# A change to a kernel

A Trainium2 kernel in Tile. Each change is traced through the code before it is run; then its result is given, and at the end why.

## The inputs

From the reference program:

~~~python
D_MODEL = 1024
BATCH = 1
SEQ = 256
DEPTH = 2
HEAD_DIM = 64
HGRN_WIDTH = D_MODEL // 4
HGRN_HEADS = HGRN_WIDTH // HEAD_DIM
HGRN_KEY_DIM = HEAD_DIM
HGRN_VAL_DIM = HEAD_DIM
HGRN_KEY_WIDTH = HGRN_HEADS * HGRN_KEY_DIM
HGRN_CHUNK = 64
ATTN_WIDTH = 3 * D_MODEL // 8
ATTN_HEADS = ATTN_WIDTH // HEAD_DIM
DILATED_PAIRS = ((128, 1), (512, 4), (2048, 16))
ATTN_BLOCK = 128
NUM_BUCKETS = 32
MAX_DISTANCE = 2048
SSM_WIDTH = D_MODEL - HGRN_WIDTH - ATTN_WIDTH
SSM_HEADS = SSM_WIDTH // HEAD_DIM
SSM_GROUPS = 2
SSM_STATE = 128
SSM_CONV = 4
SSM_CHUNK = 64
SSM_CONV_CH = SSM_WIDTH + 2 * SSM_GROUPS * SSM_STATE
MIX_WIDTH = HGRN_WIDTH + ATTN_WIDTH + SSM_WIDTH
IN_SIZES = (HGRN_KEY_WIDTH, HGRN_KEY_WIDTH, HGRN_WIDTH, HGRN_WIDTH, ATTN_WIDTH, ATTN_WIDTH, ATTN_WIDTH, SSM_WIDTH, SSM_CONV_CH, SSM_HEADS)
IN_COLS = 2 * HGRN_KEY_WIDTH + 2 * HGRN_WIDTH + 3 * ATTN_WIDTH + SSM_WIDTH + SSM_CONV_CH + SSM_HEADS
PEER_HEADS = 8
PEER_NKEYS = 128
PEER_DKEY = 128
def setup_inputs(seed=0):
    out = dict(first_inputs(seed))
    for name, value in second_inputs(seed + 1).items():
        if name != "x":
            out[name + "_2"] = value
    return out
def setup_inputs(seed=0):
    import zlib
    import numpy as np
    out = dict(_drawn_inputs(seed))
    spreads = {}
    factors = {'hgrn_norm_w': 6.446,
     'q_norm_w': 8.0,
     'k_norm_w': 8.0,
     'rel_bias': 3.554,
     'ssm_d': 5.503,
     'ssm_norm_w': 3.073,
     'ffn_norm_w': 8.0,
     'peer_w_query': 2.682,
     'peer_sub_keys': 2.692,
     'peer_down': 2.978,
     'peer_up': 2.681,
     'norm_mix_2': 4.598,
     'norm_ffn_2': 2.954,
     'norm_final_2': 8.21,
     'rg_conv_b_2': 3.059,
     'rg_b_a_2': 29.031,
     'rg_b_x_2': 22.028,
     'nsa_b_gate_2': 64.0,
     'nsa_pe_k_2': 64.0,
     'nsa_pe_v_2': 64.0}
    for name, (base, spread) in spreads.items():
        noise = np.random.default_rng([zlib.crc32(name.encode()), seed]).standard_normal(out[name].shape)
        drawn = base * np.exp(spread * noise) if base else spread * noise
        out[name] = jnp.asarray(drawn.astype(out[name].dtype))
    for name, factor in factors.items():
        out[name] = (out[name] * factor).astype(out[name].dtype)
    return out
~~~

## The kernel

This version passes the check below. Parts that the changes do not touch are left out, as marked.

~~~python
import math
from contextlib import ExitStack, nullcontext
import numpy as np
import concourse.bass as bass
import concourse.tile as tile
from concourse import mybir
from concourse._compat import with_exitstack
F32 = mybir.dt.float32
F32R = mybir.dt.float32r
F16 = mybir.dt.float16
I32 = mybir.dt.int32
U32 = mybir.dt.uint32
AF = mybir.ActivationFunctionType
OP = mybir.AluOpType
AX = mybir.AxisListType
PSUM = bass.MemoryType.PSUM
DRAM = bass.MemoryType.DRAM
P = 128
S = 256
D = 1024
DEPTH = 2
KC = D // P
NT = S // P
# ... lines 24 to 27 left out
GATE_UNIT = 32768.0
AQK, HI, AV, HG, SZ = slice(0, 768), slice(768, 1024), slice(1024, 1408), slice(1408, 1664), slice(1664, 2048)
RG_C = 8.0
NSA_HEADS = 16
NSA_CMP = 15
_COLS = {}
# ... lines 34 to 43 left out
def _consts():
    f = np.float32
    c = {}
    c["ident"] = np.eye(P, dtype=f)
# ... lines 48 to 55 left out
    add = np.full(384, NEG, f)
    use = ok & (count > 0)
    add[use] = np.log(count[use].astype(f))
    c["bucket_onehot"] = onehot
    c["rel_add"] = np.broadcast_to(add, (6, 384)).copy()
# ... lines 61 to 63 left out
    for i, lev in enumerate(HGRN_LEVELS_SMALL):
# ... lines 65 to 68 left out
    c["tree_mask"] = m.reshape(P, 192)
    tri = np.where(np.arange(P)[None, :] >= np.arange(P)[:, None], 0.0, NEG).astype(f)
    c["tri"] = np.concatenate([tri, np.zeros((P, P), f)], axis=1)
    c["upto"] = (np.arange(P)[:, None] <= np.arange(S)[None, :]).astype(f)
    dist = P + np.arange(P)[:, None] - np.arange(S)[None, :]
    c["alibi"] = np.where(dist >= 0, -dist, NEG).astype(f)
    slopes = np.exp2(-8.0 * np.arange(1, 17, dtype=f) / 16).astype(f)
    tt = np.arange(S)[:, None]
    dc = tt - (np.arange(NSA_CMP)[None, :] * 16 + 31)
    cb = np.where(dc[:, None, :] >= 0, -slopes[None, :, None] * dc[:, None, :].astype(f), NEG)
    c["cmp_bias"] = cb.astype(f).reshape(NT, P, 16 * NSA_CMP).transpose(1, 0, 2).reshape(P, -1).copy()
    c["cmp_mask"] = (dc >= 0).astype(f).reshape(NT, P, NSA_CMP).transpose(1, 0, 2).reshape(P, -1).copy()
    return c
def _cols_f(w):
    d, c = w.shape
    return np.ascontiguousarray(w.reshape(d // P, P, c // P, P).transpose(2, 1, 0, 3)).reshape(c // P, P, d)
def layout(inputs):
    x = {k: np.asarray(v) for k, v in inputs.items()}
    a = {}
    a["x"] = x["x"].reshape(S, D)
    w_in = x["w_in"]
    feat = np.concatenate([w_in[:, :, 0:512], w_in[:, :, 2560:3456]], axis=2)
    a["w_in_f"] = np.stack([_cols_f(feat[l]) for l in range(DEPTH)])
    a["w_in_dt"] = np.ascontiguousarray(w_in[:, :, 3456:3462].reshape(DEPTH, KC, P, 6).transpose(0, 2, 1, 3)).reshape(DEPTH, P, KC * 6)
    tok = np.concatenate([w_in[:, :, 1024:1792], w_in[:, :, 512:768], w_in[:, :, 1792:2176], w_in[:, :, 768:1024], w_in[:, :, 2176:2560]], axis=2)
    a["w_in_t"] = np.ascontiguousarray(tok.reshape(DEPTH, KC, P, 2, D).transpose(0, 3, 1, 2, 4))
    a["w_out"] = x["w_out"].reshape(DEPTH, KC, P, D)
    a["w_query"] = np.stack([_cols_f(x["peer_w_query"][l]) for l in range(DEPTH)])
    a["keys"] = np.ascontiguousarray(x["peer_sub_keys"].transpose(0, 1, 3, 2)).reshape(DEPTH, P, P)
    a["down"] = np.ascontiguousarray(
        x["peer_down"].reshape(DEPTH, P, P, KC, P).transpose(0, 1, 4, 3, 2)).reshape(DEPTH, P, P, D)
    a["up"] = x["peer_up"].reshape(DEPTH, P, P, D)
    a["rel_bias"] = x["rel_bias"]
    a["hgrn_norm_w"] = x["hgrn_norm_w"]
    a["ssm_norm_w"] = x["ssm_norm_w"]
    a["ssm_d"] = x["ssm_d"]
    a["ssm_a_log"] = x["ssm_a_log"]
    for n, src in (("attn_norm", "attn_norm_w"), ("ffn_norm", "ffn_norm_w"), ("norm_mix", "norm_mix_2"), ("norm_ffn2", "norm_ffn_2")):
        a[n] = x[src]
    a["norm_final"] = x["norm_final_2"].reshape(1, D)
    a["rg_w_in"] = _cols_f(x["rg_w_in_2"][0])
    wa = x["rg_w_a_2"][0].reshape(4, 2, P, 256)
    wx = x["rg_w_x_2"][0].reshape(4, 2, P, 256)
    a["rg_gates"] = np.ascontiguousarray(np.stack([wa, wx], axis=1).transpose(0, 3, 1, 2, 4)).reshape(4, P, D)
    a["rg_w_out"] = x["rg_w_out_2"][0].reshape(KC, P, D)
    a["mlp_up"] = np.stack([_cols_f(x["mlp_w_up_2"][i]) for i in range(DEPTH)])
    a["mlp_down"] = x["mlp_w_down_2"].reshape(DEPTH, 32, P, D)
    w = x["nsa_w_in_2"][0]
    q = w[:, :1024].reshape(D, 2, 2, 4, 64).transpose(0, 1, 3, 2, 4).reshape(D, 1024)
    feat = np.concatenate([q, w[:, 1024:1792], w[:, 2048:2304]], axis=1)
    a["nsa_w_f"] = _cols_f(feat)
# ... lines 120 to 130 stand in the diff
    def cols(v):
        v = np.asarray(v, np.float32).reshape(-1)
        return v.reshape(-1, P).T
    def rows6(v):
        return np.concatenate([v.T, np.zeros((P - 6, DEPTH), np.float32)], axis=0)
    parts = [
        cols(x["hgrn_lower_bounds"]),
        cols(np.concatenate([x["q_norm_w"]] * 2, axis=1)), cols(np.concatenate([x["k_norm_w"]] * 2, axis=1)),
        cols(x["ssm_conv_w"]), cols(x["ssm_conv_b"]), rows6(x["ssm_dt_bias"]),
        cols(x["rg_conv_w_2"]), cols(x["rg_conv_b_2"]),
        cols(x["rg_b_a_2"]), cols(x["rg_b_x_2"]), cols(x["rg_lambda_2"]),
    ]
    a["cols"] = np.ascontiguousarray(np.concatenate(parts, axis=1))
    for k, v in _consts().items():
        a["c_" + k] = v
    return {k: np.ascontiguousarray(v) for k, v in a.items()}
class K:
    def __init__(self, ctx, tc, a):
        self.ctx, self.tc, self.nc, self.a = ctx, tc, tc.nc, a
        nc = self.nc
        self.const = ctx.enter_context(tc.tile_pool(name="const", bufs=1))
        self.wts = ctx.enter_context(tc.tile_pool(name="wts", bufs=3))
        self.ps = ctx.enter_context(tc.tile_pool(name="ps", bufs=2, space=PSUM))
        self.dram = ctx.enter_context(tc.tile_pool(name="dr", bufs=1, space=DRAM))
        self.stream = ctx.enter_context(tc.tile_pool(name="stream", bufs=1))
# ... lines 156 to 161 left out
        self.ident = self.const.tile([P, P], F32, name="ident_sb")
    def nm(self, s):
        self.uid += 1
        return f"{s}_{self.uid}"
    def col(self, name, i=0, n=1):
        o, _ = _COLS[name]
        return self.cols[:, o + i:o + i + n]
    def bank(self, tag, bufs=None):
        return self.ps.tile([P, 512], F32, tag=tag, name=self.nm("ps" + tag), bufs=bufs)
    def load_x(self, src):
        for t in range(NT):
            for j in range(2):
                js = slice(j * 512, (j + 1) * 512)
                self.nc.scalar.dma_start(self.x[:, t, js], src[t * P:(t + 1) * P, js])
        self.nc.scalar.dma_start(self.ident, self.a["c_ident"])
# ... lines 177 to 183 left out
    def rstd_dve(self, pool, ss, n, width, tag):
        nc = self.nc
        T = lambda s, dt=F32: pool.tile([P, n], dt, tag=tag + s, name=self.nm("rs" + s))
        m, y, t = T("m"), T("y"), T("t")
# ... lines 188 to 191 left out
        for _ in range(3):
# ... lines 193 to 200 left out
    def chunk(self, src, width=D, wide=None):
        nc = self.nc
        raw = self.wts.tile([P, D], F32, tag="raw", name=self.nm("raw"), bufs=4)[:, :width]
        nc.sync.dma_start(raw, src)
        return self.split(raw, self.wts, "w", width)
    def split(self, src, pool, tag, width):
        nc = self.nc
        hi = pool.tile([P, D], F32R, tag=tag + "hi", name=self.nm("hi"), bufs=3)[:, :width]
        lo = pool.tile([P, D], F32R, tag=tag + "lo", name=self.nm("lo"), bufs=3)[:, :width]
        ha, la = self.behind.pop(0) if self.behind else (None, None)
        with self.issue_after(ha):
            nc.scalar.copy(hi, src)
        with self.issue_after(la):
            nc.vector.tensor_sub(lo, src, hi)
        return hi, lo
    def issue_after(self, ins):
        return self.tc.issue_after(ins.ins) if ins is not None else nullcontext()
    def feat_mm(self, ps, wh, wl, xh, xl, m=P, kc=KC):
        nc = self.nc
        if self.first_mm:
            self.first_mm = False
            seq = [(w, x, k) for w, x in ((wh, xh), (wl, xh), (wh, xl)) for k in range(kc)]
        else:
            seq = [(w, x, k) for k in range(kc) for w, x in ((wh, xh), (wh, xl), (wl, xh))]
        for i, (w, x, k) in enumerate(seq):
            nc.tensor.matmul(ps, w[:, k], x[:, k], start=i == 0, stop=i == len(seq) - 1)
    def tok_mm(self, acc, wh, wl, xh, xl, first, last, widths=(512, 512), ts=range(NT)):
        nc = self.nc
        off = [sum(widths[:i]) for i in range(len(widths))]
        for t in ts:
            xs = slice(t * P, (t + 1) * P)
            for n, w in enumerate(widths):
                nc.tensor.matmul(acc[t][n][:, :w], xh[:, xs], wh[:, off[n]:off[n] + w], start=first, stop=False)
            for n, w in enumerate(widths):
                nc.tensor.matmul(acc[t][n][:, :w], xh[:, xs], wl[:, off[n]:off[n] + w], start=False, stop=False)
            for n, w in enumerate(widths):
                nc.tensor.matmul(acc[t][n][:, :w], xl[:, xs], wh[:, off[n]:off[n] + w], start=False, stop=last)
    def accs(self):
        return [[self.bank("acc", 4) for _ in range(2)] for _ in range(NT)]
    def sum_to_x(self, n, scale=None):
        nc = self.nc
        acc = self.accs()
        held, seen = [], [0]
        def put(wh, wl, xh, xl):
            i = seen[0]
            seen[0] += 1
            if i < n - 3:
                self.tok_mm(acc, wh, wl, xh, xl, i == 0, False)
                return
            held.append((wh, wl, xh, xl, i == 0, i == n - 1))
            if i < n - 1:
                return
            for t in range(NT):
                for h in held[:-1]:
                    self.tok_mm(acc, *h, ts=(t,))
                wh, wl, xh, xl = held[-1][:4]
                ts_ = slice(t * P, (t + 1) * P)
                for j in range(2):
                    js = slice(j * 512, (j + 1) * 512)
                    for x_, w_ in ((xl, wh), (xh, wh), (xh, wl)):
                        nc.tensor.matmul(acc[t][j], x_[:, ts_], w_[:, js], start=False, stop=w_ is wl)
                    xs = self.x[:, t, j * 512:(j + 1) * 512]
                    if scale is None:
                        self.added = nc.vector.tensor_tensor(xs, xs, acc[t][j], op=OP.add)
                    else:
                        self.added = nc.vector.scalar_tensor_tensor(xs, acc[t][j], scale, xs, op0=OP.mult, op1=OP.add)
        return put
    def transposed(self, src, dst_h, dst_l, ks):
        nc = self.nc
        for k0 in range(0, len(ks), 2):
# ... lines 271 to 277 left out
            bv = b[:, :n * S].rearrange("p (k t) -> p k t", k=n)
# ... lines 279 to 295 left out
    def norm_T(self, pool, wname, wi):
        nc = self.nc
        src = self.a[wname]
        w = self.wts.tile([P, D], F32, tag="raw", name=self.nm("nw"), bufs=4)
        nc.sync.dma_start(w, bass.AP(tensor=src.tensor, offset=src.offset + wi * D, ap=[[0, P], [1, D]]))
        xs = pool.tile([P, NT, D], F32, tag="big", name=self.nm("nxs"), bufs=1)
        xh = self.stream.tile([P, KC, S], F32R, tag="xh", name=self.nm("xh"))
        xl = self.stream.tile([P, KC, S], F32R, tag="xl", name=self.nm("xl"))
        sq = [self.squares(pool, t, xs[:, t]) for t in range(NT)]
        parts = []
        for t in range(NT):
            sc = self.normed(pool, t, sq[t][0], w, xs[:, t])
            for j in range(2):
                b = self.bank("acc", 4)
                for k in range(4):
                    o = j * 512 + k * P
                    nc.tensor.transpose(b[:, k * P:(k + 1) * P], xs[:, t, o:o + P], self.ident)
                d = (slice(None), slice(4 * j, 4 * j + 4), slice(t * P, (t + 1) * P))
                parts.append((xl[d], b.rearrange("p (k t) -> p k t", k=4), xh[d]))
        with self.issue_after(sq[1][1]):
            for _, b, h in parts:
                cp = nc.scalar.copy(h, b)
        with self.issue_after(sc):
            for l, b, h in parts:
                nc.vector.tensor_tensor(l, b, h, op=OP.subtract)
        self.behind = [(None, self.added), (sq[1][1], sc), (cp, sc)]
        self.first_mm = True
        return xh, xl
    def bcast_rows(self, pool, src, width, name):
        t = pool.tile([P, width], F32, name=name)
        self.nc.scalar.dma_start(t, bass.AP(tensor=src.tensor, offset=src.offset, ap=[[0, P], [1, width]]))
        return t
    def softplus(self, pool, x, n, w, tag):
        nc = self.nc
        T = lambda s: pool.tile([P, w], F32, tag=tag + s, name=self.nm(tag + s))[:n]
        u, z, z2, r = T("u"), T("z"), T("z2"), T("r")
        nc.scalar.activation(u, x, AF.Abs)
        nc.scalar.activation(u, u, AF.Exp, scale=-1.0)
# ... lines 334 to 344 left out
    def setup_first(self):
# ... lines 346 to 368 left out
        oh, ra, rb = raw[:32, 0:384], raw[:6, 384:768], raw[:32, 768:774]
# ... lines 370 to 398 left out
    def hgrn_pre(self, l, pool, q_ps, f_ps):
        nc = self.nc
        T = lambda n: pool.tile([P, 2 * S], F32, name=self.nm(n), tag="h" + n)
        qT = T("q")
        nc.scalar.activation(qT, q_ps, AF.Copy, scale=0.125)
        e, lg, key = T("e"), T("lg"), T("key")
        nc.scalar.activation(e, f_ps, AF.Exp, scale=-1.0)
# ... lines 406 to 419 left out
        for m in (128, 64, 32, 16, 8, 4, 2, 1):
            n = 2 * S // (2 * m)
            v4 = lambda t_: t_.rearrange("p (n two m) -> p n two m", two=2, m=m)
            bv = v4(b)
# ... lines 424 to 434 left out
    def hgrn_post(self, pool, opool, levels, u):
# ... lines 436 to 447 left out
        at = (self.at0, self.at1)
        for t in range(NT):
            for p in range(2):
                b = self.bank("g")
                bv = b[:, :S].rearrange("p (h t) -> p h t", h=2)
# ... lines 453 to 476 left out
        for t in range(NT):
            ov = o[:, t * S:(t + 1) * S].rearrange("p (h v) -> p h v", h=4)
            for h in range(4):
                vs = slice(HI.start + h * 64, HI.start + h * 64 + 64)
# ... lines 481 to 489 left out
        nc.vector.tensor_reduce(ss, hn, axis=AX.X, op=OP.add)
# ... lines 491 to 498 left out
        nc.scalar.activation(th, g, AF.Tanh, scale=0.5)
        nc.vector.scalar_tensor_tensor(th, th, 1.0, g, op0=OP.add, op1=OP.mult)
        nc.vector.tensor_tensor(mix[:, :, 0:256], hn.rearrange("p (t h) v -> p t (h v)", t=2), th, op=OP.mult)
    def attention(self, l, pool, u):
# ... lines 503 to 513 left out
        for c2 in range(3):
            b = self.bank("acc", 4)
            for j in range(2):
                for t in range(NT):
                    c = 2 * c2 + j
                    src = n[:, t].rearrange("p h d -> p (h d)")[:, c * P:(c + 1) * P]
# ... lines 520 to 527 left out
        for t in range(NT):
            w = P * (t + 1)
            per = 512 // w
            p = pool.tile([P, 6, w], F32, tag=f"ap{t}", name=self.nm("ap"))
            mx = pool.tile([P, 6], F32, tag="amx", name=self.nm("amx"), bufs=2)
            sm = pool.tile([P, 6], F32, tag="asm", name=self.nm("asm"), bufs=2)
            pv = p.rearrange("p (g two) s -> p g two s", two=2)
            rv = self.relb.rearrange("p (g two) s -> p g two s", two=2)
            for odd in range(2):
                rr = slice(odd * 64, odd * 64 + 64)
# ... lines 538 to 551 left out
            for h0 in range(0, 6, 4):
                nh = min(4, 6 - h0)
                for sb in range(t + 1):
# ... lines 555 to 557 left out
                    dst = pt0[:, h0:h0 + nh, t * P:(t + 1) * P] if sb == 0 else pt1[:, h0:h0 + nh]
# ... lines 559 to 580 left out
        nc.scalar.activation(y, ps, AF.Identity, scale=w(3), bias=self.cwh[:, 56 + l * 7 + i:56 + l * 7 + i + 1])
# ... lines 582 to 607 left out
    def ssm(self, mpool, pool, xy, dts):
# ... lines 609 to 637 left out
        for t in range(NT):
            o = self.bank("g")
            for h in range(6):
                vs = slice(h * 64, h * 64 + 64)
                oh = o[:, vs]
# ... lines 643 to 667 left out
    def mixer(self, l):
        nc, a, tc = self.nc, self.a, self.tc
        with tc.tile_pool(name=f"mix{l}", bufs=1) as pool:
            xh, xl = self.norm_T(pool, "attn_norm", l)
# ... lines 672 to 676 left out
            v3 = lambda t_: t_.rearrange("p (k m) -> p k m", k=KC)
# ... lines 678 to 680 left out
            def tgroup(grp):
                acc = self.accs()
# ... lines 683 to 688 left out
            with tc.tile_pool(name=f"as{l}", bufs=1) as ap_:
                with tc.tile_pool(name=f"hg{l}", bufs=1) as hp:
# ... lines 691 to 718 left out
                mh = self.stream.tile([P, KC, S], F32R, tag="xh", name=self.nm("mh"))
                ml = self.stream.tile([P, KC, S], F32R, tag="xl", name=self.nm("ml"))
                put = self.sum_to_x(KC)
                def out(*ks):
                    self.transposed(mix, mh, ml, ks)
                    for k in ks:
                        wh, wl = self.chunk(a["w_out"][l, k])
                        put(wh, wl, mh[:, k], ml[:, k])
                with tc.tile_pool(name=f"gt{l}", bufs=1) as gp:
# ... lines 728 to 748 left out
    def peer(self, l):
        nc, a, tc = self.nc, self.a, self.tc
        QB = 32
        v3 = lambda t_: t_.rearrange("p (k m) -> p k m", k=KC)
        with tc.tile_pool(name=f"peer{l}", bufs=1) as pool:
# ... lines 754 to 756 left out
            put = None
# ... lines 758 to 765 left out
            with tc.tile_pool(name=f"sel{l}", bufs=1) as sp:
                keys = sp.tile([P, P], F32, name=self.nm("keys"), tag="keys")
                nc.scalar.dma_start(keys, a["keys"][l])
                xh, xl = self.norm_T(sp, "ffn_norm", l)
                qT = sp.tile([P, KC, S], F32, name=self.nm("qT"), tag="big")
# ... lines 771 to 783 left out
            with tc.tile_pool(name=f"gph{l}", bufs=1) as gp:
                def up_block(b):
                    nonlocal put
                    if put is None:
                        put = self.sum_to_x(P, 1.0 / GATE_UNIT)
                    if b % 2 == 0:
                        src = ca[:, at(b):at(b) + 2].rearrange("p b t -> p (b t)")
# ... lines 791 to 838 left out
    def select(self, sp, qT, keys, sel, gates):
# ... lines 840 to 851 left out
        gt = sp.tile([P, NT, 8, 16], F32, tag="gt", name=self.nm("gt"))
# ... lines 853 to 908 left out
        sm = sp.tile([P, NT, 8], F32, tag="gsm", name=self.nm("gsm"))
        nc.vector.tensor_reduce(sm, gt, axis=AX.X, op=OP.add)
        nc.vector.reciprocal(sm, sm)
        nc.vector.tensor_tensor(gt, gt, sm[:, :, :, None].to_broadcast([P, NT, 8, 16]), op=OP.mult)
        yield
        b = [self.bank("g") for _ in range(2)]
        for t in range(NT):
            for i in range(3):
                src = ix[:, i, t] if i < 2 else gt[:, t]
                o = (i % 2 * NT + t) * P
                nc.tensor.transpose(b[i // 2][:, o:o + P], src.rearrange("p h k -> p (h k)"), self.ident)
# ... lines 920 to 923 left out
        nc.vector.scalar_tensor_tensor(gates[:, 1], gb, GATE_UNIT, gates[:, 0], op0=OP.mult, op1=OP.subtract)
# ... lines 925 to 934 left out
    def rglru(self):
        nc, a, tc = self.nc, self.a, self.tc
        v3 = lambda t_: t_.rearrange("p (k m) -> p k m", k=KC)
        with tc.tile_pool(name="rg", bufs=1) as pool:
            xh, xl = self.norm_T(pool, "norm_mix", 0)
            T = lambda n: pool.tile([P, KC, S], F32, tag=n, name=self.nm(n))
            xb, y, tr, ti, av, th, u = (T(n) for n in ("xb", "y", "tr", "ti", "av", "th", "u"))
# ... lines 942 to 944 left out
            sc = lambda i: self.rgc[:, i:i + 1]
            def branch(i):
                wh, wl = self.chunk(a["rg_w_in"][KC + i])
                b = self.bank("a")
                self.feat_mm(b[:, :S], v3(wh), v3(wl), xh, xl)
                nc.scalar.activation(xb[:, i], b[:, :S], AF.Identity, scale=cw(3, i), bias=self.col("rg_conv_b", i))
# ... lines 951 to 953 left out
                nc.scalar.copy(xbh[:, i], xb[:, i])
                nc.vector.tensor_sub(xbl[:, i], xb[:, i], xbh[:, i])
            def gates(n):
                wh, wl = self.chunk(a["rg_gates"][n])
                v = lambda w: w.rearrange("p (g k m) -> p g k m", g=2, k=2)
                for g in range(2):
                    b = self.bank("g")
                    for dc in range(2):
                        ds_ = slice(dc * P, dc * P + P)
                        self.feat_mm(b[:, dc * S:(dc + 1) * S], v(wh)[:, g, :, ds_], v(wl)[:, g, :, ds_],
                                     xbh[:, 2 * n:2 * n + 2], xbl[:, 2 * n:2 * n + 2], kc=2)
                    for dc in range(2):
                        i = 2 * n + dc
                        nc.scalar.activation((tr, ti)[g][:, i], b[:, dc * S:(dc + 1) * S], AF.Tanh, scale=0.5,
                                             bias=self.rgh[:, g * 8 + i:g * 8 + i + 1])
                for i in (2 * n, 2 * n + 1):
                    nc.scalar.activation(av[:, i], tr[:, i], AF.Exp, scale=sc(i), bias=sc(i))
                    last = nc.scalar.activation(th[:, i], tr[:, i], AF.Tanh, scale=sc(8 + i), bias=sc(8 + i))
                s = slice(2 * n, 2 * n + 2)
# ... lines 973 to 978 left out
            def side(i):
                wh, wl = self.chunk(a["rg_w_in"][i])
                if i % 2 == 0:
                    banks.append(self.bank("acc", 4))
                self.feat_mm(banks[-1][:, i % 2 * S:(i % 2 + 1) * S], v3(wh), v3(wl), xh, xl)
# ... lines 984 to 991 left out
            mh = self.stream.tile([P, KC, S], F32R, tag="xh", name=self.nm("mh"))
            ml = self.stream.tile([P, KC, S], F32R, tag="xl", name=self.nm("ml"))
            for n in range(4):
                s = slice(2 * n, 2 * n + 2)
                with self.issue_after(last):
                    root = nc.scalar.activation(u[:, s], u[:, s], AF.Sqrt)
            for n in range(4):
                s = slice(2 * n, 2 * n + 2)
                with self.issue_after(root):
                    nc.scalar.activation(y[:, s], banks[n].rearrange("p (k t) -> p k t", k=2), AF.Gelu_apprx_tanh)
# ... lines 1002 to 1005 left out
                nc.scalar.copy(mh[:, s], y[:, s])
                nc.vector.tensor_sub(ml[:, s], y[:, s], mh[:, s])
            put = self.sum_to_x(KC)
            for k in range(KC):
                wh, wl = self.chunk(a["rg_w_out"][k])
                put(wh, wl, mh[:, k], ml[:, k])
    def mlp(self, i):
        nc, a, tc = self.nc, self.a, self.tc
        v3 = lambda t_: t_.rearrange("p (k m) -> p k m", k=KC)
        with tc.tile_pool(name=f"mlp{i}", bufs=3) as pool:
            xh, xl = self.norm_T(pool, "norm_ffn2", i)
            put = self.sum_to_x(32)
            ring = []
            def up(f):
                b = self.bank("a")
                wh, wl = self.chunk(a["mlp_up"][i, f])
                self.feat_mm(b[:, :S], v3(wh), v3(wl), xh, xl)
                r = pool.tile([P, S], F32, tag="mr", name=self.nm("mr"))
                nc.scalar.activation(r, b[:, :S], AF.Relu)
                nc.gpsimd.tensor_tensor(r, r, r, op=OP.mult)
                uh = pool.tile([P, S], F32R, tag="muh", name=self.nm("muh"), bufs=4)
                ul = pool.tile([P, S], F32R, tag="mul", name=self.nm("mul"), bufs=4)
                nc.scalar.copy(uh, r)
                nc.vector.tensor_sub(ul, r, uh)
                ring.append((uh, ul))
            def down(f):
                wh, wl = self.chunk(a["mlp_down"][i, f])
                uh, ul = ring[f]
                put(wh, wl, uh, ul)
            for f in range(32):
                up(f)
                if f >= 2:
                    down(f - 2)
            down(30)
            down(31)
# ... lines 1041 to 1112 stand in the diff
                self.tok_mm(acc, wh, wl, xh[:, k], xl[:, k], k == 0, k == KC - 1, widths=(256, 304))
            for t in range(NT):
# ... lines 1115 to 1213 stand in the diff
            w = self.bcast_rows(pool, self.a["norm_final"], D, "nfw")
            y = pool.tile([P, NT, D], F32, name="fy")
            for t in range(NT):
                self.normed(pool, t, self.squares(pool, t, y[:, t])[0], w, y[:, t])
                nc.sync.dma_start(out[t * P:(t + 1) * P, :], y[:, t])
    def common(self):
        self.setup_consts()
        self.ones = self.const.tile([P, S], F32, name="ones")
        self.nc.gpsimd.memset(self.ones, 1.0)
@with_exitstack
def tile_kernel(ctx: ExitStack, tc: tile.TileContext, a, out):
    k = K(ctx, tc, a)
    k.load_x(a["x"])
    k.common()
    k.setup_first()
    for l in range(DEPTH):
        k.mixer(l)
        if l == 0:
            k.setup_peer()
            k.setup_second()
# ... lines 1234 to 1239 left out
def kernel(**inputs):
# ... lines 1241 to 1246 left out
    for name, v in arrays.items():
        a[name[3:]] = nc.dram_tensor(name, v.shape, mybir.dt.from_np(v.dtype), kind="ExternalInput").ap()
# ... lines 1249 to 1252 left out
    return r.results[0]["out_0_dram"].reshape(1, S, D)
~~~

## The check

Each version is built for the chip and then run in the instruction-level simulator with its race detector on. The run must end, and the outputs must be finite and agree with the reference within bounds. A version can fail by a data race, a semaphore race, a deadlock, NaN or inf, wrong values, a read of memory that it has not written, or a refusal by the build. The simulator fills memory that was never written with NaN and refuses most reads of bytes that still belong to an earlier tile. Tile gives a tile its slot at its first write; tiles of one tag take their slots in the order in which the code first writes them, while other ready work may be reordered; a deadlock over slots is found when the kernel is built. The race detector takes semaphore waits and drains, with what follows from them, as order. Queue order serves between TensorE's matmuls and transposes, except in the row-tile case below; on another engine it does not order a compute instruction's write after an earlier compute instruction's read, whatever the distance. It also counts as data races, when nothing orders them, two engines on one PSUM bank and 32-partition quadrant, reads included; two matmuls from different row tiles of one tiling mode into one bank and quadrant; and two Pool instructions in which different Q7 cores both read or both write the same 16 partitions, the cores being counted from each operand's start partition. A wait on an engine's compute instruction covers its earlier compute instructions. Most reads of SBUF or PSUM bytes last written under another tensor's name are refused, padding included.

## Change 1, to the kernel above

~~~diff
--- before.py
+++ after.py
@@ -120,11 +120,13 @@
     wt = np.concatenate([w[:, 1792:2048], w[:, 2304:2608]], axis=1)
     a["nsa_w_t"] = np.ascontiguousarray(wt.reshape(KC, P, 560))
     a["nsa_b_gate"] = x["nsa_b_gate_2"].reshape(1, 48)
+    codes = []
     for n in ("k", "v"):
-        w1 = x[f"nsa_w1_{n}_2"][0].reshape(32, 64, 64)
-        w1t = w1.transpose(1, 0, 2)
-        a[f"nsa_w1{n}"] = np.ascontiguousarray(np.concatenate([w1t, w1t], axis=0)).reshape(P, 2048)
-        a[f"nsa_pe{n}"] = np.ascontiguousarray(x[f"nsa_pe_{n}_2"][0].T)
+        w1 = x[f"nsa_w1_{n}_2"][0].reshape(2, 16, 64, 64)
+        a[f"nsa_w1{n}"] = np.ascontiguousarray(w1.transpose(0, 2, 1, 3)).reshape(P, 1024)
+        lo, hi = x[f"nsa_pe_{n}_2"][0].reshape(2, 16, 64).transpose(0, 2, 1)
+        codes.append(np.stack([np.concatenate([lo, hi]), np.concatenate([hi, lo])], axis=1))
+    a["nsa_pe"] = np.ascontiguousarray(np.stack(codes, axis=2)).reshape(P, 64)
     w2k = x["nsa_w2_k_2"][0]
     a["nsa_w2"] = np.ascontiguousarray(np.concatenate([w2k, w2k, x["nsa_w2_v_2"][0]], axis=1))
     a["nsa_w_out"] = x["nsa_w_out_2"][0].reshape(KC, P, D)
@@ -1041,72 +1043,54 @@
     def nsa(self):
         nc, a, tc = self.nc, self.a, self.tc
         v3 = lambda t_: t_.rearrange("p (k m) -> p k m", k=KC)
-        N = NSA_CMP
+        N, L = NSA_CMP, 16
         with tc.tile_pool(name="nsa", bufs=1) as pool:
-            with tc.tile_pool(name="nsw", bufs=1) as wp:
-                w1 = [wp.tile([P, 32, 64], F32, name=self.nm("w1"), tag=f"w1{n}") for n in "kv"]
-                pe = [wp.tile([64, 32], F32, name=self.nm("pe"), tag=f"pe{n}") for n in "kv"]
-                for j, n in enumerate("kv"):
-                    nc.scalar.dma_start(w1[j].rearrange("p l e -> p (l e)"), a[f"nsa_w1{n}"])
-                    nc.scalar.dma_start(pe[j], a[f"nsa_pe{n}"])
-                w2 = wp.tile([64, 192], F32, name=self.nm("w2"), tag="w2")
-                nc.scalar.dma_start(w2, a["nsa_w2"])
-                pec = []
-                for j in range(2):
-                    b = self.bank("g")
-                    for l in range(32):
-                        nc.tensor.matmul(b[:31, :64], pe[j][:, l:l + 1].to_broadcast([64, 31]), w1[j][:64, l], start=l == 0, stop=l == 31)
-                    t = wp.tile([31, 64], F32, name=self.nm("pec"), tag=f"pec{j}")
-                    nc.vector.tensor_copy(t, b[:31, :64])
-                    pec.append(t)
-                xh, xl = self.norm_T(pool, "norm_mix", 1)
-                bg = self.bcast_rows(pool, a["nsa_b_gate"], 48, "nsabg")
-                alibi = pool.tile([P, S], F32, name=self.nm("alibi"), tag="alibi")
-                nc.scalar.dma_start(alibi, a["c_alibi"])
-                cbias = pool.tile([P, NT, 16 * N], F32, name=self.nm("cbias"), tag="cbias")
-                nc.scalar.dma_start(cbias.rearrange("p t n -> p (t n)"), a["c_cmp_bias"])
-                cmask = pool.tile([P, NT, N], F32, name=self.nm("cmask"), tag="cmask")
-                nc.scalar.dma_start(cmask.rearrange("p t n -> p (t n)"), a["c_cmp_mask"])
-                qT = pool.tile([P, KC, S], F32, name=self.nm("nq"), tag="nq")
-                kvc = pool.tile([P, 4, S], F32, name=self.nm("kvc"), tag="kvc")
-                kT = pool.tile([P, 2, 2, S], F32, name=self.nm("nk"), tag="nk")
-                for i in (8, 9, 10, 11, 0, 1, 2, 3, 4, 5, 6, 7, 12, 13, 14, 15):
-                    wh, wl = self.chunk(a["nsa_w_f"][i])
-                    b = self.bank("a")
-                    self.feat_mm(b[:, :S], v3(wh), v3(wl), xh, xl)
-                    if i < 8:
-                        nc.scalar.activation(qT[:, i], b[:, :S], AF.Copy, scale=0.125)
-                    elif i < 12:
-                        nc.scalar.copy(kvc[:, i - 8], b[:, :S])
-                    else:
-                        nc.scalar.copy(kT[:, (i - 12) // 2, (i - 12) % 2], b[:, :S])
-                hT = [wp.tile([64, 4, N], F32, name=self.nm("hT"), tag=f"hT{j}") for j in range(2)]
-                for j in range(2):
-                    for half in range(2):
-                        r = slice(half * 64, half * 64 + 64)
-                        b = self.bank("g")
-                        for l in range(32):
-                            src = kvc[r, 2 * j:2 * j + 2].rearrange("p c t -> p (c t)")[:, l:l + 481:16]
-                            nc.tensor.matmul(b[:31, :64], src, w1[j][r, l], start=l == 0, stop=l == 31)
-                        hh = wp.tile([31, 64], F32, name=self.nm("hh"), tag="hh", bufs=2)
-                        nc.vector.tensor_tensor(hh, b[:31, :64], pec[j], op=OP.add)
-                        nc.scalar.activation(hh, hh, AF.Gelu_apprx_tanh)
-                        b2 = self.bank("g")
-                        nc.tensor.transpose(b2[:64, :31], hh, self.ident[:31, :31])
-                        nc.vector.tensor_copy(hT[j][:, half:4:2], b2[:64, :32].rearrange("p (c n) -> p c n", c=2)[:, :, :N])
-                b = self.bank("g")
-                nc.tensor.matmul(b[:, :60], w2[:, 0:128], hT[0].rearrange("p g n -> p (g n)"), start=True, stop=True)
-                kc = pool.tile([P, 4, N], F32, name=self.nm("kc"), tag="kc")
-                nc.vector.tensor_copy(kc, b[:, :60].rearrange("p (g n) -> p g n", g=4))
-                vc = pool.tile([P, 4, 64], F32, name=self.nm("vc"), tag="vc")
-                b = self.bank("g")
-                for hq in range(4):
-                    for g in range(4):
-                        nc.tensor.matmul(b[32 * hq:32 * hq + N, g * 64:(g + 1) * 64], hT[1][:, g], w2[:, 128:192], start=True, stop=True)
-                for hq in range(4):
-                    nc.vector.tensor_copy(vc[32 * hq:32 * hq + N], b[32 * hq:32 * hq + N, :256].rearrange("p (g e) -> p g e", g=4))
-            vt = pool.tile([P, NT, 512], F32, name=self.nm("vt"), tag="vt")
-            gt = pool.tile([P, NT, 48], F32, name=self.nm("gt"), tag="gt")
+            xh, xl = self.norm_T(pool, "norm_mix", 1)
+            T = lambda n, shape, bufs=1: pool.tile(shape, F32, name=self.nm(n), tag=n, bufs=bufs)
+            def load(n, shape, src):
+                t = T(n, shape)
+                d = " ".join("abc"[:len(shape) - 1])
+                nc.scalar.dma_start(t.rearrange(f"p {d} -> p ({d})"), src)
+                return t
+            pe = load("pe", [P, 2, 2, L], a["nsa_pe"])
+            w1 = [load("w1" + n, [P, L, 64], a["nsa_w1" + n]) for n in "kv"]
+            w2 = T("w2", [64, 192])
+            nc.scalar.dma_start(w2, a["nsa_w2"])
+            bg = self.bcast_rows(pool, a["nsa_b_gate"], 48, "nsabg")
+            cbias = load("cbias", [P, NT, 16 * N], a["c_cmp_bias"])
+            cmask = load("cmask", [P, NT, N], a["c_cmp_mask"])
+            alibi = T("alibi", [P, S])
+            nc.scalar.dma_start(alibi, a["c_alibi"])
+            qT = T("nq", [P, KC, S])
+            kT = T("nk", [P, 2, 2, S])
+            kvp = T("kvp", [P, 2, 4, L * N])
+            moved = T("moved", [P, 2, 2, L * N])
+            def project(i):
+                wh, wl = self.chunk(a["nsa_w_f"][i])
+                b = self.bank("a")
+                self.feat_mm(b[:, :S], v3(wh), v3(wl), xh, xl)
+                return b[:, :S]
+            def query(i):
+                nc.scalar.activation(qT[:, i], project(i), AF.Copy, scale=0.125)
+            def key(br, c):
+                nc.scalar.copy(kT[:, c, br], project(12 + 2 * br + c))
+            bl = lambda t_: t_.rearrange("p (n l) -> p n l", l=L)
+            for i in range(4):
+                j, c = i // 2, i % 2
+                ps = project(8 + i)
+                for m, dst in ((0, lambda h: kvp[:, j, 2 * c + h]), (1, lambda h: moved[:, j, c])):
+                    for h in range(2):
+                        r = slice(64 * h, 64 * h + 64)
+                        o = L * (h ^ m)
+                        nc.vector.tensor_tensor(bl(dst(h)[r]), bl(ps[r, o:o + L * N]),
+                                                pe[r, m, j, None, :].to_broadcast([64, N, L]), op=OP.add)
+                if c == 1:
+                    nc.scalar.dma_start(kvp[64:, j, 0:4:2], moved[:64, j])
+                    nc.scalar.dma_start(kvp[:64, j, 1:4:2], moved[64:, j])
+            key(0, 0)
+            key(1, 0)
+            vt = T("vt", [P, NT, 512])
+            gt = T("gt", [P, NT, 48])
             acc = self.accs()
             for k in range(KC):
                 wh, wl = self.chunk(a["nsa_w_t"][k], width=560)
@@ -1115,99 +1099,153 @@
                 nc.scalar.copy(vt[:, t, :256], acc[t][0][:, :256])
                 nc.scalar.copy(vt[:, t, 256:], acc[t][1][:, :256])
                 nc.vector.tensor_tensor(gt[:, t], acc[t][1][:, 256:304], bg, op=OP.add)
-                nc.scalar.activation(gt[:, t], gt[:, t], AF.Tanh, scale=0.5)
-                nc.vector.tensor_scalar(gt[:, t], gt[:, t], 0.5, 0.5, op0=OP.mult, op1=OP.add)
+            query(0)
+            hk = T("hk", [64, 4 * N])
+            hv = T("hv", [64, 4, 4, 32])
+            nc.gpsimd.memset(hv, 0.0)
+            for j in range(2):
+                b = self.bank("g")
+                for l in range(L):
+                    nc.tensor.matmul(b[:64, :4 * N], w1[j][:, l], kvp[:, j, :, l:l + L * (N - 1) + 1:L], start=l == 0, stop=l == L - 1)
+                dst, src = (hk, b[:64, :4 * N]) if j == 0 else (hv[:, :, 0, :N], b[:64, :4 * N].rearrange("p (g n) -> p g n", g=4))
+                gelu = nc.scalar.activation(dst, src, AF.Gelu_apprx_tanh)
+            b = self.bank("g")
+            nc.tensor.matmul(b[:, :4 * N], w2[:, 0:128], hk, start=True, stop=True)
+            kc = T("kc", [P, 4, N])
+            nc.vector.tensor_copy(kc, b[:, :4 * N].rearrange("p (g n) -> p g n", g=4))
+            vc = T("vc", [P, 4, 64])
+            nc.vector.tensor_copy(hv[:, :, 1:, :N], hv[:, :, 0:1, :N].to_broadcast([64, 4, 3, N]))
+            b = self.bank("g")
+            for g in range(4):
+                nc.tensor.matmul(b[:, g * 64:(g + 1) * 64], hv[:, g].rearrange("p q n -> p (q n)"), w2[:, 128:192], start=True, stop=True)
+            nc.vector.tensor_copy(vc, b[:, :256].rearrange("p (g e) -> p g e", g=4))
+            with self.issue_after(gelu):
+                nc.scalar.activation(gt, gt, AF.Tanh, scale=0.5)
+            nc.vector.tensor_scalar(gt, gt, 0.5, 0.5, op0=OP.mult, op1=OP.add)
             gv = gt.rearrange("p t (h b) -> p t h b", b=3)
-            pcT = pool.tile([P, 4, S], F32, name=self.nm("pcT"), tag="pcT")
-            for t in range(NT):
-                sc = pool.tile([P, 16, N], F32, name=self.nm("sc"), tag="sc", bufs=2)
+            for i in range(1, 4):
+                query(i)
+            pcT = T("pcT", [P, 4, S])
+            def compressed(pr):
+                sc = T("sc", [P, NT, 8, N])
+                hs = slice(8 * pr, 8 * pr + 8)
                 for half in range(2):
                     r = slice(half * 64, half * 64 + 64)
                     b = self.bank("g")
-                    bv = b[:, :8 * N].rearrange("p (c n) -> p c n", c=8)
-                    for c in range(KC):
-                        nc.tensor.matmul(bv[:, c], qT[r, c, t * P:(t + 1) * P], kc[r, 2 * (c // 4) + half], start=True, stop=True)
-                    for gp in range(2):
-                        g = 2 * gp + half
-                        nc.vector.tensor_tensor(sc[:, 4 * g:4 * g + 4], bv[:, 4 * gp:4 * gp + 4],
-                                                cbias[:, t, g * 4 * N:(g + 1) * 4 * N].rearrange("p (h n) -> p h n", h=4), op=OP.add)
-                mx = pool.tile([P, 16], F32, name=self.nm("cmx"), tag="cmx", bufs=2)
+                    bv = b[:, :NT * 4 * N].rearrange("p (t c n) -> p t c n", t=NT, c=4)
+                    for t in range(NT):
+                        for c in range(4):
+                            nc.tensor.matmul(bv[:, t, c], qT[r, 4 * pr + c, t * P:(t + 1) * P], kc[r, 2 * pr + half], start=True, stop=True)
+                    o = (8 * pr + 4 * half) * N
+                    nc.vector.tensor_tensor(sc[:, :, 4 * half:4 * half + 4], bv,
+                                            cbias[:, :, o:o + 4 * N].rearrange("p t (h n) -> p t h n", h=4), op=OP.add)
+                mx = T("cmx", [P, NT, 8])
                 nc.vector.tensor_reduce(mx, sc, axis=AX.X, op=OP.max)
-                nc.vector.tensor_tensor(sc, sc, mx[:, :, None].to_broadcast([P, 16, N]), op=OP.subtract)
+                nc.vector.tensor_tensor(sc, sc, mx[:, :, :, None].to_broadcast([P, NT, 8, N]), op=OP.subtract)
                 nc.scalar.activation(sc, sc, AF.Exp)
-                nc.vector.tensor_tensor(sc, sc, cmask[:, t, None, :].to_broadcast([P, 16, N]), op=OP.mult)
+                nc.vector.tensor_tensor(sc, sc, cmask[:, :, None, :].to_broadcast([P, NT, 8, N]), op=OP.mult)
                 nc.vector.tensor_reduce(mx, sc, axis=AX.X, op=OP.add)
                 nc.vector.tensor_scalar(mx, mx, 1e-30, None, op0=OP.max)
                 nc.vector.reciprocal(mx, mx)
-                nc.vector.tensor_tensor(mx, mx, gv[:, t, :, 0], op=OP.mult)
-                pc = pool.tile([P, 16, 32], F32, name=self.nm("pc"), tag="pc", bufs=2)
+                nc.vector.tensor_tensor(mx, mx, gv[:, :, hs, 0], op=OP.mult)
+                pc = T("pc", [P, NT, 8, 32], bufs=2)
                 nc.gpsimd.memset(pc, 0.0)
-                nc.vector.tensor_tensor(pc[:, :, :N], sc, mx[:, :, None].to_broadcast([P, 16, N]), op=OP.mult)
+                nc.vector.tensor_tensor(pc[:, :, :, :N], sc, mx[:, :, :, None].to_broadcast([P, NT, 8, N]), op=OP.mult)
                 b = self.bank("g")
-                for g in range(4):
-                    nc.tensor.transpose(b[:, g * P:(g + 1) * P], pc[:, 4 * g:4 * g + 4].rearrange("p h n -> p (h n)"), self.ident)
-                nc.scalar.copy(pcT[:, :, t * P:(t + 1) * P], b.rearrange("p (g t) -> p g t", g=4))
-            oh = self.stream.tile([P, KC, S], F32R, tag="xh", name=self.nm("oh"))
-            ol = self.stream.tile([P, KC, S], F32R, tag="xl", name=self.nm("ol"))
+                for half in range(2):
+                    for t in range(NT):
+                        o = half * S + t * P
+                        nc.tensor.transpose(b[:, o:o + P], pc[:, t, 4 * half:4 * half + 4].rearrange("p h n -> p (h n)"), self.ident)
+                nc.scalar.copy(pcT[:, 2 * pr:2 * pr + 2], b.rearrange("p (g t) -> p g t", g=2))
             slopes = [2.0 ** (-8.0 * (h + 1) / 16) for h in range(16)]
-            for g in range(4):
+            pT = {}
+            def attend(g, t):
                 r = slice((g % 2) * 64, (g % 2) * 64 + 64)
                 c0 = 4 * (g // 2)
-                pT = {}
+                w = P * (t + 1)
+                per = 512 // (2 * w)
+                if t == 0:
+                    for sb in range(2):
+                        pT[g, sb] = T(f"pT{sb}", [P, 2, 4, S if sb == 0 else P], bufs=2)
+                s = T("ns", [P, 4, 2, S], bufs=3).rearrange("p h b s -> p (h b s)")[:, :8 * w].rearrange("p (h b s) -> p h b s", h=4, b=2)
+                mx, sm = T("nmx", [P, 4, 2], bufs=3), T("nsm", [P, 4, 2], bufs=3)
+                for h0 in range(0, 4, per):
+                    b = self.bank("a")
+                    bv = b.rearrange("p (h b s) -> p h b s", h=per, b=2)
+                    for hh in range(h0, h0 + per):
+                        nc.tensor.matmul(bv[:, hh - h0], qT[r, c0 + hh, t * P:(t + 1) * P], kT[r, g // 2, :, :w], start=True, stop=True)
+                    for hh in range(h0, h0 + per):
+                        nc.vector.scalar_tensor_tensor(s[:, hh], alibi[:, None, S - w:].to_broadcast([P, 2, w]), slopes[4 * g + hh],
+                                                       bv[:, hh - h0], op0=OP.mult, op1=OP.add)
+                nc.vector.tensor_reduce(mx, s, axis=AX.X, op=OP.max, negate=True)
+                for hh in range(4):
+                    for br in range(2):
+                        nc.scalar.activation(s[:, hh, br], s[:, hh, br], AF.Exp, bias=mx[:, hh, br:br + 1], accum_out=sm[:, hh, br:br + 1])
+                nc.vector.reciprocal(sm, sm)
+                nc.vector.tensor_tensor(sm, sm, gv[:, t, 4 * g:4 * g + 4, 1:3], op=OP.mult)
+                for hh in range(4):
+                    for br in range(2):
+                        nc.vector.tensor_scalar(s[:, hh, br], s[:, hh, br], sm[:, hh, br:br + 1], None, op0=OP.mult)
                 for br in range(2):
-                    for sb in range(2):
-                        pT[br, sb] = pool.tile([P, 4, S if sb == 0 else P], F32, tag=f"pT{br}{sb}", name=self.nm("pT"), bufs=2)
-                    for t in range(NT):
-                        w = P * (t + 1)
-                        s = pool.tile([P, 4, S], F32, tag="ns", name=self.nm("ns"), bufs=3)[:, :, :w]
-                        mx = pool.tile([P, 4], F32, tag="nmx", name=self.nm("nmx"), bufs=3)
-                        sm = pool.tile([P, 4], F32, tag="nsm", name=self.nm("nsm"), bufs=3)
-                        for h2 in range(2):
-                            b = self.bank("a")
-                            for j in range(2):
-                                hh = 2 * h2 + j
-                                nc.tensor.matmul(b[:, j * w:(j + 1) * w], qT[r, c0 + hh, t * P:(t + 1) * P], kT[r, br, g // 2, :w],
-                                                 start=True, stop=True)
-                            for j in range(2):
-                                hh = 2 * h2 + j
-                                nc.vector.scalar_tensor_tensor(s[:, hh], alibi[:, S - w:], slopes[4 * g + hh], b[:, j * w:(j + 1) * w],
-                                                               op0=OP.mult, op1=OP.add)
-                        nc.vector.tensor_reduce(mx, s, axis=AX.X, op=OP.max, negate=True)
+                    for sb in range(t + 1):
+                        b = self.bank("g")
                         for hh in range(4):
-                            nc.scalar.activation(s[:, hh], s[:, hh], AF.Exp, bias=mx[:, hh:hh + 1], accum_out=sm[:, hh:hh + 1])
-                        nc.vector.reciprocal(sm, sm)
-                        nc.vector.tensor_tensor(sm, sm, gv[:, t, 4 * g:4 * g + 4, 1 + br], op=OP.mult)
-                        for hh in range(4):
-                            nc.vector.tensor_scalar(s[:, hh], s[:, hh], sm[:, hh:hh + 1], None, op0=OP.mult)
-                        for sb in range(t + 1):
-                            b = self.bank("g")
-                            for hh in range(4):
-                                nc.tensor.transpose(b[:, hh * P:(hh + 1) * P], s[:, hh, sb * P:(sb + 1) * P], self.ident)
-                            dst = pT[br, sb][:, :, t * P:(t + 1) * P] if sb == 0 else pT[br, sb]
-                            nc.scalar.copy(dst, b.rearrange("p (h t) -> p h t", h=4))
-                bks = [self.bank("acc", 4) for _ in range(2)]
-                for par in range(2):
-                    orow = slice(par * 64, par * 64 + 64)
-                    for j in range(2):
-                        hh = 2 * j + par
-                        for t in range(NT):
-                            o = bks[j][orow, t * P:(t + 1) * P]
-                            tsl = slice(t * P, (t + 1) * P)
-                            for br in range(2):
-                                vs = slice(br * 256 + g * 64, br * 256 + g * 64 + 64)
-                                nc.tensor.matmul(o, vt[:, 0, vs], pT[br, 0][:, hh, tsl], start=br == 0, stop=False)
-                                if t:
-                                    nc.tensor.matmul(o, vt[:, 1, vs], pT[br, 1][:, hh], start=False, stop=False)
-                            rr = slice(32 * hh, 32 * hh + N)
-                            nc.tensor.matmul(o, vc[rr, g], pcT[rr, g, tsl], start=False, stop=True)
-                for j in range(2):
-                    c = 2 * g + j
-                    nc.scalar.copy(oh[:, c], bks[j][:, :S])
-                    nc.vector.tensor_tensor(ol[:, c], bks[j][:, :S], oh[:, c], op=OP.subtract)
-            put = self.sum_to_x(KC)
-            for k in range(KC):
+                            nc.tensor.transpose(b[:, hh * P:(hh + 1) * P], s[:, hh, br, sb * P:(sb + 1) * P], self.ident)
+                        dst = pT[g, sb][:, br, :, t * P:(t + 1) * P] if sb == 0 else pT[g, sb][:, br]
+                        nc.scalar.copy(dst, b.rearrange("p (h t) -> p h t", h=4))
+            oh = ol = None
+            def outputs(g, tag):
+                nonlocal oh, ol
+                if oh is None:
+                    oh = pool.tile([P, KC, S], F32R, tag="oh", name=self.nm("oh"))
+                    ol = pool.tile([P, KC, S], F32R, tag="ol", name=self.nm("ol"))
+                b = self.bank(*tag)
+                for hh in range(4):
+                    o = b[(hh % 2) * 64:(hh % 2) * 64 + 64, hh // 2 * S:(hh // 2 + 1) * S]
+                    for br in range(2):
+                        vs = slice(br * 256 + g * 64, br * 256 + g * 64 + 64)
+                        nc.tensor.matmul(o, vt[:, 0, vs], pT[g, 0][:, br, hh], start=br == 0, stop=False)
+                        nc.tensor.matmul(o[:, P:], vt[:, 1, vs], pT[g, 1][:, br, hh], start=False, stop=False)
+                    rr = slice(32 * hh, 32 * hh + N)
+                    nc.tensor.matmul(o, vc[rr, g], pcT[rr, g], start=False, stop=True)
+                d = slice(2 * g, 2 * g + 2)
+                bv = b.rearrange("p (c t) -> p c t", c=2)
+                nc.scalar.copy(oh[:, d], bv)
+                nc.vector.tensor_tensor(ol[:, d], bv, oh[:, d], op=OP.subtract)
+            put = None
+            def out(k):
+                nonlocal put
+                if put is None:
+                    put = self.sum_to_x(KC)
                 wh, wl = self.chunk(a["nsa_w_out"][k])
                 put(wh, wl, oh[:, k], ol[:, k])
+            attend(0, 0)
+            query(4)
+            compressed(0)
+            attend(0, 1)
+            query(5)
+            attend(1, 0)
+            query(6)
+            outputs(0, ("acc", 4))
+            attend(1, 1)
+            query(7)
+            key(0, 1)
+            outputs(1, ("acc", 4))
+            key(1, 1)
+            attend(2, 0)
+            out(0)
+            compressed(1)
+            attend(2, 1)
+            out(1)
+            attend(3, 0)
+            out(2)
+            outputs(2, ("g",))
+            attend(3, 1)
+            out(3)
+            out(4)
+            outputs(3, ("g",))
+            for k in (5, 6, 7):
+                out(k)
     def final(self, out):
         nc = self.nc
         with self.tc.tile_pool(name="fin", bufs=1) as pool:
~~~

### Trace

1. The hunks, in order.
- Layout: `nsa_w1k/v` become [128, 1024], partition `half*64+d`, columns (l<16, e). `nsa_pe` is [128, 64] as (m, j, l); m=0 holds lo on rows 0:64 and hi on 64:128, m=1 the swap.
- Head of `nsa`: pool `nsw` goes and everything lives in `nsa` (bufs=1). New tiles `kvp` [P,2,4,240] and `moved` [P,2,2,240], DVE adds from bank "a", two SBUF-to-SBUF DMAs per j; `kT` becomes (c, br).
- Compression: 16 matmuls with K=128 into "g", new `hk`, `hv`; the gate Tanh moves after the Gelu.
- `compressed(pr)`, `attend(g, t)`, `outputs(g, tag)`, `out(k)`: one bank per g, `oh`/`ol` in new tags, interleaved calls over banks "a", "g", "acc".

2. Is `kvp` fully written and correct? Chunk 8+i, with j=i//2 and c=i%2, holds group 2c on rows 0:64 and group 2c+1 on rows 64:128.
- m=0, h=0: o=0, `kvp[0:64, j, 2c]` = tokens 0:240 + lo.
- m=0, h=1: o=16, `kvp[64:, j, 2c+1]` = tokens 16:256 + hi.
- m=1, h=0: o=16, `moved[0:64, j, c]` = group 2c, tokens 16:256, + pe m=1 rows 0:64 = hi.
- m=1, h=1: o=0, `moved[64:, j, c]` = group 2c+1 + lo.
The DMAs carry `moved[:64, j]` to `kvp[64:, j, 0:4:2]` and `moved[64:, j]` to `kvp[:64, j, 1:4:2]` after c=1. Each group then has lo on top and hi below, as `w1` needs. Each add has one PSUM input and one SBUF input on the same partitions.

3. Compression matmul. The slice `l:l+225:16` gives 15 columns; l=15 ends at 239 < 240. Output [64, 60], ordered (g n). `hv` is zeroed, the Gelu writes q=0, the copy fills q=1..3 from disjoint bytes. `hv[:, g]` as a [64, 128] stationary operand gives vc rows 32q+n, zero elsewhere, so all 128 partitions of `b[:, :256]` are written before the copy.

4. `compressed(pr)`: heads 8pr+4half.. belong to g=2pr+half; `kc[r, 2*pr+half]`, the offset `o` into `cbias` and `gv[:, :, hs, 0]` agree. Each half has its own bank, so row tiles 0 and 64 stay apart. `compressed(0)` follows query(0..3); `compressed(1)` follows query(7). `pcT[:, 2pr:2pr+2]` is written before outputs(0) and outputs(2).

5. `attend`. t=0: w=128, per=2, bv [2,2,128]; t=1: w=256, per=1, bv [1,2,256]. Both fill 512 columns. `kT[r, 0]` comes from key(0,0), key(1,0); `kT[r, 1]` from key(0,1), key(1,1), both before attend(2,0). `12+2*br+c` matches the old `(i-12)//2, (i-12)%2`. `pT[g,0]` is complete after t=1, `pT[g,1]` is written at t=1, and outputs(g) follows attend(g,1) for all four g.

6. Slots. `pT0` has 2: g=0, g=1, then g=2 at attend(2,0) after outputs(0), g=3 after outputs(1). "acc" has 4: the `vt` accumulators, then outputs(0) and outputs(1), then the four of `sum_to_x` at out(0), which follow the evacuation of both. outputs(2) and (3) use "g". The held `put`s are i=5,6,7, three chunks for `bufs=3` of `whi`/`wlo`; out(4) is issued at once since 4 < 5, and it needs only `oh[:, 4]` and `ol[:, 4]` from outputs(2). Tags `oh`/`ol` are separate from `xh`/`xl`, which query(7) still reads. Every wait points backwards in program order, so no cycle forms.

7. SBUF growth. Pool `nsa` in bytes per partition: big 8192, pe 256, w1 8192, w2 768, nsabg 192, cbias 1920, cmask 128, alibi 1024, nq 8192, nk 4096, kvp 7680, moved 3840, vt 4096, gt 384, hk 256, hv 2048, kc 256, vc 1024, pcT 4096, sc 960, pc 4096, pT0 16384, pT1 8192, ns 24576, oh+ol 16384, small tags under 1024: about 125 KiB. Outside: wts 40 KiB, xh, xl, x 24 KiB. Sum about 189 KiB against ≈208. The `const` tiles and those of `squares`/`normed` are left out, so the total cannot be formed.

8. Written-bits in `outputs`. hh=0: rows 0:64, columns 0:256, start on br=0; the group closes before hh=1 (rows 64:128). hh=2 starts on rows 0:64, columns 256:512, clearing bits of a finished group, data intact. `o[:, P:]` adds onto bits set by the first matmul. `oh[:, 2g+hh//2]` with rows by hh%2 matches the old layout. The values close.

9. Row tiles in `outputs`. Does the last matmul of each head collide with another head's? `nc.tensor.matmul(o, vc[rr, g], pcT[rr, g], ...)` has `rr = slice(32*hh, 32*hh+15)`: K=15, M=64. The Trainium skill ("TensorE: Matmul & The Clock Gate") states that the row tile comes from the operands' start partition.
- hh=0: row tile 0, output rows 0:64 of `b`.
- hh=1: row tile 32, rows 64:128.
- hh=2: row tile 64, rows 0:64 of the same `b`.
- hh=3: row tile 96, rows 64:128.
hh=0 and hh=2 have one tiling mode, different row tiles, one bank and quadrants 0-1; hh=1 and hh=3 likewise on quadrants 2-3.

10. How did the old code stand? `bks[j]` with `hh = 2*j+par` and `orow` by par: bank 0 held hh=0 on rows 0:64 and hh=1 on rows 64:128, bank 1 held hh=2 and hh=3. Every bank and quadrant saw one 32-row tile. That separation is what `b = self.bank(*tag)` removes.

11. Does a wait order hh=0's `vc` matmul before hh=2's? Their outputs are columns 0:256 and 256:512, so no byte is shared, and both are TensorE instructions, which Tile orders by the queue only. The Trainium skill ("PSUM — Partial Sum Buffer") states that different row tiles cannot use one bank at once and that software must synchronise them; disjoint columns do not help. Between them stand eight full-row matmuls and hh=1's `vc` matmul, none waiting on a TensorE increment. Their waits are on ACT copies of `pT` and `pcT`, which follow transposes issued before outputs(0), not hh=0's matmul. No ACT or DVE access to `b` comes until the evacuation after hh=3. The check does not take queue order across row tiles, so the pair is unordered.

12. Weighing. Steps 2 to 6 and 8 close. Space in step 7 is open with roughly 19 KiB for unseen tiles; a refusal would come first but is only possible. The row-tile conflict of steps 9 to 11 follows from printed lines on every schedule and is first met in outputs(0, ("acc", 4)). The forecast is a data race on that PSUM bank between hh=0 and hh=2.

Verdict before the run: it fails with a data race (chance of passing: 17 in 100).

### Result

The version failed with a data race.

~~~text
PsumBankConflict: PSUM bank conflict (core 0): PE WRITE(psacc_3636_24383) and the earlier PE WRITE(psacc_3636_24383) both use PSUM bank 4, partitions 0-31, and nothing orders them: the earlier instruction is PE instruction #17981 and engine PE is only synchronized with PE instructions through #17968. PSUM collision: two Tensor Engine matmuls from different row tiles (stationary operands at SBUF partitions 0 and 64, tiling mode 32x64) write the same PSUM bank quadrant (partitions 0-63 and 0-63) without ordering. The PE array runs different row tiles of one tiling mode concurrently; on trn2 this is NRT error 1004 (PSUM_COLLISION) at 4 or more fp32 columns per matmul and silently wrong sums at 1-2 columns.
Prior Instruction I-24388 :  PE Matmult out=[dt.float32@psacc_3636_24383_set:[[512, 64], [1, 256]]] in=[dt.float32@pcT_3586_24095_set:[[1024, 15], [1, 256]], dt.float32@vc_3572_23989_set:[[256, 15], [1, 64]]] start_tensor_calc=False stop_tensor_calc=True tile_size=(32, 64) tile_position=(0, 0) 
Current Instruction I-24398 :  PE Matmult out=[dt.float32@psacc_3636_24383_set+256:[[512, 64], [1, 256]]] in=[dt.float32@pcT_3586_24095_set+65536:[[1024, 15], [1, 256]], dt.float32@vc_3572_23989_set+16384:[[256, 15], [1, 64]]] start_tensor_calc=False stop_tensor_calc=True tile_size=(32, 64) tile_position=(64, 0) 
~~~

## Trying a fix

Steps 9 to 11 found it: I-24388 is the hh=0 `vc` matmul, tile position (0, 0), I-24398 is hh=2 at (64, 0), both in psacc_3636_24383. Splitting `b = self.bank(*tag)` into two banks, indexed by `hh // 2`, separates these pairs in all four `outputs` calls.

~~~diff
--- before.py
+++ after.py
@@ -1200,7 +1200,7 @@
                     oh = pool.tile([P, KC, S], F32R, tag="oh", name=self.nm("oh"))
                     ol = pool.tile([P, KC, S], F32R, tag="ol", name=self.nm("ol"))
-                b = self.bank(*tag)
+                bks = [self.bank(*tag) for _ in range(2)]
                 for hh in range(4):
-                    o = b[(hh % 2) * 64:(hh % 2) * 64 + 64, hh // 2 * S:(hh // 2 + 1) * S]
+                    o = bks[hh // 2][(hh % 2) * 64:(hh % 2) * 64 + 64, :S]
                     for br in range(2):
                         vs = slice(br * 256 + g * 64, br * 256 + g * 64 + 64)
@@ -1209,8 +1209,8 @@
                     rr = slice(32 * hh, 32 * hh + N)
                     nc.tensor.matmul(o, vc[rr, g], pcT[rr, g], start=False, stop=True)
-                d = slice(2 * g, 2 * g + 2)
-                bv = b.rearrange("p (c t) -> p c t", c=2)
-                nc.scalar.copy(oh[:, d], bv)
-                nc.vector.tensor_tensor(ol[:, d], bv, oh[:, d], op=OP.subtract)
+                for j in range(2):
+                    c = 2 * g + j
+                    nc.scalar.copy(oh[:, c], bks[j][:, :S])
+                    nc.vector.tensor_tensor(ol[:, c], bks[j][:, :S], oh[:, c], op=OP.subtract)
             put = None
             def out(k):
~~~

Each bank and quadrant now sees one 32-row tile: bank 0 has hh=0 and hh=1 on different quadrants, bank 1 hh=2 and hh=3. The first two calls take all four "acc" slots before `out(0)`; the last two take both "g" slots, and every wait points to earlier code. PSUM slots and SBUF bytes do not grow. A fault after the first conflict may still be hidden, but the printed later steps close, so passing is likely. Chance of passing: 86 in 100.

The patched version passed the check.

The run confirms that with two banks per `outputs` call the conflict is gone and the whole check passes, so the space and the slots suffice too; the patched version was not run on a chip. The patch cures the fault. It gives up the change's single bank per g and the evacuation of a group in one copy and one subtraction, and `outputs(2)` and `outputs(3)` each take both "g" slots.

## Why change 1 failed

The deciding rule comes from the message, and the Trainium skill ("PSUM — Partial Sum Buffer") agrees: different row tiles of one tiling mode must not write one bank and quadrant unsynchronized. The kernel before the change had the same `vc` matmul, in one piece of 128 columns per `t`, protected by `bks[j]` with `hh = 2 * j + par`.

An overlap on a chip gives error 1004 at 256 columns; whether the pair overlaps with nine matmuls between was not run.

The trace in hindsight. Steps 9 to 11 decided it, and step 12 placed the pair in `outputs(0, ("acc", 4))`. The nine matmuls counted between the two match the ids from I-24388 to I-24398.

Step 7 left its total open because of the left-out `const`, `squares` and `normed` tiles; its listed tags recount to 127232 bytes. The version built, which settles the space doubt and bears out step 6, that no cycle over slots forms. Step 11 inferred that no wait covered hh=0's matmul; the message's #17968 against #17981 confirms it. The hh=1 and hh=3 pair is not reported by the run, and the patched version separates it as well.

To carry over. When a change merges PSUM banks or puts more matmuls into one, list for every matmul with partition-sliced operands its operand start partition, tiling mode, bank and output quadrants. Writes from two different row tiles of one mode into the same bank and quadrant need a wait or an explicit drain that orders them, separate banks or quadrants, operands moved to one start partition, or full-row matmuls over zero-padded operands, even when their columns are disjoint.
